# A change to a kernel

A Trainium2 kernel in raw Bass. Each change is traced through the code before it is run; then its result is given, and at the end why.

## The inputs

From the reference program:

~~~python
D_MODEL = 1024
BATCH = 1
SEQ = 512
DEPTH = 2
HEAD_DIM = 64
N_Q_HEADS = 8
N_KV_HEADS = 2
GQA_GROUP = N_Q_HEADS // N_KV_HEADS
WINDOW = 128
ROPE_THETA = 10000.0
RET_HEADS = 4
RET_QK_DIM = 128
RET_V_DIM = 2 * RET_QK_DIM
RET_CHUNK = 128
RET_THETA = 10000.0
D_FF = 4 * D_MODEL
EPS = 1e-6
ATT_Q = N_Q_HEADS * HEAD_DIM
ATT_KV = N_KV_HEADS * HEAD_DIM
RET_QK = RET_HEADS * RET_QK_DIM
RET_V = RET_HEADS * RET_V_DIM
SPLIT_SIZES = (ATT_Q, ATT_KV, ATT_KV, RET_QK, RET_QK, RET_V, RET_V, D_MODEL, D_MODEL)
W_IN = sum(SPLIT_SIZES)
SPLIT_POINTS = tuple(int(v) for v in np.cumsum(SPLIT_SIZES)[:-1])
GRID_W = 64
CTX_LEN = 256
D_MIX = D_MODEL
D_MLSTM = D_MIX // 2
D_NA = D_MIX - D_MLSTM
H_MLSTM = D_MLSTM // HEAD_DIM
H_NA = D_NA // HEAD_DIM
N_GATE = 4 * H_MLSTM
D_IN = 4 * D_MLSTM + 3 * D_NA + N_GATE
MLSTM_CHUNK = 64
NA_ROWS_MAX = 8
NA_COLS = 16
D_FF_2 = 4 * D_MODEL
N_MOD = 6
ROPE_BASE = 10000.0
F_BIAS_LO = 3.0
F_BIAS_HI = 6.0
_drawn_inputs = setup_inputs
def setup_inputs(seed=0):
    out = dict(first_inputs(seed))
    for name, value in second_inputs(seed + 1).items():
        if name != "x":
            out[name + "_2"] = value
    return out
def setup_inputs(seed=0):
    import zlib
    import numpy as np
    out = dict(_drawn_inputs(seed))
    spreads = {}
    factors = {'sinks': 6.938,
     'norm1_g_2': 5.777,
     'mlstm_norm_g_2': 8.0,
     'rpb_2': 8.0,
     'norm2_g_2': 4.381,
     'final_g_2': 2.844}
    for name, (base, spread) in spreads.items():
        noise = np.random.default_rng([zlib.crc32(name.encode()), seed]).standard_normal(out[name].shape)
        drawn = base * np.exp(spread * noise) if base else spread * noise
        out[name] = jnp.asarray(drawn.astype(out[name].dtype))
    for name, factor in factors.items():
        out[name] = (out[name] * factor).astype(out[name].dtype)
    return out
~~~

## The kernel

This version passes the check below. Parts that the changes do not touch are left out, as marked.

~~~python
P = 128
D_MODEL, SEQ, DEPTH = 1024, 512, 2
KT = D_MODEL // P
TT = SEQ // P
D_FF = 4 * D_MODEL
QUARTERS = D_FF // D_MODEL
EPS = 1e-6
HEAD = 64
WINDOW = 128
ATT_HEADS, ATT_GROUPS = 8, 2
ATT_Q, ATT_KV = 512, 128
RET_HEADS, RET_QK, RET_V = 4, 128, 256
CTX = 256
ALL = CTX + SEQ
ST = ALL // P
CT = CTX // P
GRID_W, GRID_ROWS, NA_COLS, NA_ROWS = 64, 8, 16, 8
H2 = 8
NMOD = 6
RING, RAW = 4, 2
# ... lines 21 to 49 left out
    at = np.cumsum([0, ATT_Q, ATT_KV, ATT_KV, RET_HEADS * RET_QK, RET_HEADS * RET_QK,
                    RET_HEADS * RET_V, RET_HEADS * RET_V, D_MODEL])
# ... lines 52 to 64 left out
        rows = np.concatenate(pair)
# ... lines 66 to 120 left out
def hybrid_then_dit(nc, dram, out):
# ... lines 122 to 124 left out
    F, R = mybir.dt.float32, mybir.dt.float32r
    ALU, ACT, AX = mybir.AluOpType, mybir.ActivationFunctionType, mybir.AxisListType
    ds = bass.ds
    KB = 1024
    BASE = 16512
    def sb(name, at, shape, dt=F):
        return nc.alloc_sbuf_tensor_at(name, [P, *shape], dt, offset=BASE + int(at))
    x = sb("x", 0, [KT, SEQ])
    w_raw = sb("w_raw", 24 * KB, [RAW, KT * P])
    w_hi = sb("w_hi", 32 * KB, [RING, KT * P], R)
    w_lo = sb("w_lo", 48 * KB, [RING, KT * P], R)
    h_hi = sb("h_hi", 64 * KB, [KT, SEQ], R)
    h_lo = sb("h_lo", 88 * KB, [KT, SEQ], R)
    CONST = 112 * KB
    c0 = sb("c0", CONST, [3 * P])
    ident, ones, swap_half = c0[:, 0:P], c0[:, P:2 * P], c0[:, 2 * P:3 * P]
# ... lines 141 to 158 left out
    DYN = 135 * KB
# ... lines 160 to 191 left out
    c_hi = sb("c_hi", 64 * KB, [KT, ALL], R)
    c_lo = sb("c_lo", 88 * KB, [KT, ALL], R)
    C2 = 2 * SEQ + 2 * P + GRID_W
    c2 = sb("c2", CONST + 1536, [C2])
    rope_cos, rope_sin = c2[:, 0:SEQ], c2[:, SEQ:2 * SEQ]
    causal = [c2[:, 2 * SEQ:2 * SEQ + P], c2[:, 2 * SEQ + P:2 * SEQ + 2 * P]]
    col_mask = c2[:, 2 * SEQ + 2 * P:C2]
    GATE = CONST + 1536 + 4 * C2
# ... lines 200 to 208 left out
    sq_2 = sb("sq_2", DYN + 48 * KB, [2, ALL])
    hf_2 = sb("hf_2", DYN + 54 * KB, [2, ALL])
    diag_2 = sb("diag_2", DYN + 60 * KB, [ST, P])
    qn = sb("qn", DYN, [4, ALL])
    kn = sb("kn", DYN + 12 * KB, [4, ALL])
# ... lines 214 to 241 stand in the diff
    cx_spill = nc.dram_tensor("cx_spill", [P, KT, CTX], F, kind="Internal").ap()
    m_spill = nc.dram_tensor("m_spill", [2, H2, ALL], F, kind="Internal").ap()
    RET_COL = [0, 512, 896, 1152, 1280]
    ctx = ExitStack()
    with ctx:
        ps = ctx.enter_context(nc.psum_tensor("ps", [P, 8, SEQ], F))
# ... lines 248 to 254 left out
        hi_ready, lo_ready, chunk_used = sem("hi_ready"), sem("lo_ready"), sem("chunk_used")
        bank_read = [sem(f"bank_read{j}") for j in range(RING)]
# ... lines 257 to 277 left out
        units = [(n, g, i) for n in range(TT) for g in range(ATT_GROUPS) for i in range(2)]
        cx_loaded, c2_loaded, xf_done, spilled, reloaded = sem("cx_loaded"), sem("c2_loaded"), sem("xf_done"), sem("spilled"), sem("reloaded")
        mod_ready, gain_ready = sem("mod_ready"), sem("gain_ready")
        z_ready, zrot_ready, ztok_ready, rope_part, rope_2 = sem("z_ready"), sem("zrot_ready"), sem("ztok_ready"), sem("rope_part"), sem("rope_2")
# ... lines 282 to 284 left out
        ns_ready, nsx_done, nsc_done, nmx_done, nneg_ready = sem("ns_ready"), sem("nsx_done"), sem("nsc_done"), sem("nmx_done"), sem("nneg_ready")
        nexp_done, nrec_done, np_ready, npt_ready = sem("nexp_done"), sem("nrec_done"), sem("np_ready"), sem("npt_ready")
        npt_copied, npv_ready, nhi_ready, nlo_ready = sem("npt_copied"), sem("npv_ready"), sem("nhi_ready"), sem("nlo_ready")
# ... lines 288 to 293 left out
        G_VN, G_GATE, G_QM, G_VM, G_OM, G_OUT2, G_UP = 2, 3, 4, 6, 7, 8, 10
        START_2 = DEPTH * G1
        X, C = slice(CTX, ALL), slice(0, CTX)
# ... lines 297 to 303 stand in the diff
            return list(range(t, CT)) if t < CT else list(range(CT)) + list(range(t, ST))
        def gw_layout(first):
            at, runs, where = 0, [[] for _ in range(ST)], {}
# ... lines 307 to 344 left out
        def _(pe):
# ... lines 346 to 405 left out
                def scores(u):
                    n, g, i = units[u]
                    rows = slice(g * HEAD, (g + 1) * HEAD)
                    keys = slice(max(n - 1, 0) * P, (n + 1) * P)
                    wide = keys.stop - keys.start
                    for e in range(2):
                        last = nc.tensor.matmul(ps[:, u % 2, e * 2 * P:e * 2 * P + wide], aq[rows, 2 * i + e, n * P:(n + 1) * P],
                                                ak[rows, keys], start=True, stop=True)
                    last.then_inc(sc_ready, 1)
                def weighted(u):
                    n, g, i = units[u]
                    pe.wait_ge(pt_copied, l * N_ATT + (u + 1))
                    if u >= 2:
                        pe.wait_ge(olo_ready, l * N_ATT + (u - 1))
                    first = 0 if n else 1
                    for b in range(first, 2):
                        last = nc.tensor.matmul(ps[g * HEAD:(g + 1) * HEAD, 4 + u % 2, 0:2 * P],
                                                av[:, n - 1 + b, g * HEAD:(g + 1) * HEAD], pt_sb[:, u % 2, b, :, :],
                                                start=(b == first), stop=(b == 1))
                    last.then_inc(pv_ready, 1)
# ... lines 426 to 542 left out
            def chunk_2(g, j, hi, lo, need_ctx=True, pads=0):
                arrive(g, j, pads)
                for k in range(KT):
                    last = blocks_2(j, k, hi(k), lo(k), need_ctx)
# ... lines 547 to 605 stand in the diff
                for t in range(ST):
                    bank = ps[:, 0, t * P:(t + 1) * P] if t < TT else ps[:, 1, (t - TT) * P:(t - TT + 1) * P]
                    last = nc.tensor.transpose(bank, key_w[:, t * P:(t + 1) * P], ident)
                last.then_inc(key_ready, 1)
                pe.wait_ge(key_copied, L + 1)
                def scores(h):
                    rows = slice(h % 2 * HEAD, h % 2 * HEAD + HEAD)
# ... lines 613 to 622 stand in the diff
                    b = 4 + 2 * (h % 2)
                    pe.wait_ge(mg_ready, L * N_UNITS + (h + 1) * ST)
                    if h >= 2:
# ... lines 626 to 640 left out
                for f in range(4):
                    for t in range(first, ST):
                        bank = ps[:, 2 * f + 1, t * P:(t + 1) * P] if t < CT else ps[:, 2 * f, (t - CT) * P:(t - CT + 1) * P]
# ... lines 644 to 646 left out
            for L in range(DEPTH):
                need_ctx = L + 1 < DEPTH
                first = 0 if need_ctx else CT
                g0 = START_2 + L * G2
                nz = L * 16
# ... lines 652 to 654 left out
                with pe.Fori(0, G_VN) as i:
                    for j in range(RING):
                        normed(g0 + i, j)
# ... lines 658 to 680 stand in the diff
                    pe.wait_ge(bank_read[j], g0 + G_OM + 3)
                mlstm(L, first)
                pe.wait_ge(ylo_ready, L * 4 + 4)
                y_hi = lambda k: ym_hi[:, k, :] if k < 4 else yn_hi[:, k - 4, :]
# ... lines 685 to 703 left out
        def _(act):
            def split(g, j):
                act.wait_ge(chunk_used, g * RING + (j + 1))
                act.wait_ge(raw_ready[j % RAW], g * 32 + 16 * (RING // RAW + 1 + j // RAW))
                nc.scalar.activation(w_hi[:, j, :], w_raw[:, j % RAW, :], ACT.Copy).then_inc(hi_ready, 1)
# ... lines 709 to 839 left out
            def norm_2(n, first, m, L, col, read=None):
                for k in range(KT):
# ... lines 842 to 849 left out
                    nc.scalar.activation(sq_2[:, k % 2, X], x[:, k, :], ACT.Square).then_inc(sq_ready, 1)
                act.wait_ge(sq_used, n * KT + KT)
                nc.scalar.activation(rms[:, 0, first:ST], ps[:, 4, first:ST], ACT.Sqrt, bias=eps[:, 0:1], scale=1.0 / D_MODEL).then_inc(std_ready, 1)
                if m is None:
                    return
                for k in range(KT):
                    act.wait_ge(hf_ready, m * KT + (k + 1))
                    at = L * ADA + col + k
                    if first == 0:
                        nc.scalar.activation(c_hi[:, k, C], hf_2[:, k % 2, C], ACT.Identity, bias=mod[:, 1, at:at + 1])
                    nc.scalar.activation(c_hi[:, k, X], hf_2[:, k % 2, X], ACT.Identity, bias=mod[:, 0, at:at + 1]).then_inc(hhi_ready, 1)
# ... lines 861 to 912 stand in the diff
                nc.scalar.activation(cum_f[f, :], cum_f[f, :], ACT.Exp).then_inc(gate_a, 1)
                act.wait_ge(gate_a, L * 3 + 1)
                nc.scalar.activation(cum_f[f, :], cum_f[f, :], ACT.Ln, bias=ones[f, 0:1]).then_inc(gate_a, 1)
            def gate_rows_end(L):
                act.wait_ge(gate_v, L * 9 + 9)
                for d in range(2):
                    act.dma_start(m_spill[d, :, :], run_m[32 * d:32 * d + H2, :]).then_inc(m_stored, 16)
                nc.scalar.activation(key_w[64:P, :], key_w[64:P, :], ACT.Exp, scale=-1.0).then_inc(gate_a, 1)
            def mlstm(L, first):
                runs, where = gw_layout(first)
                last_row = first * P
# ... lines 924 to 930 stand in the diff
                nc.scalar.activation(key_t[:, 0:TT, :], ps[:, 0, :].rearrange("p (t c) -> p t c", t=TT), ACT.Copy)
                nc.scalar.activation(key_t[:, TT:ST, :], ps[:, 1, 0:CTX].rearrange("p (t c) -> p t c", t=CT), ACT.Copy).then_inc(key_copied, 1)
                act.wait_ge(key_copied, L + 1)
                for h in range(H2):
                    act.wait_ge(m_loaded[h % 2], (L * 4 + h // 2 + 1) * 16)
                    act.wait_ge(mdiag_ready, L * H2 + h + 1)
                    for s in range(ST):
                        for d, t0, t1, at in runs[s]:
                            for a, b in ((t0, s), (s + 1, t1)) if t0 <= s < t1 else ((t0, t1),):
                                if a < b:
                                    last = nc.scalar.activation(gw[:, h % 2, at + (a - t0) * P:at + (b - t0) * P], m_row[:, h % 2, d, a * P:b * P], ACT.Exp,
                                                                bias=key_t[:, s, 32 * d + h:32 * d + h + 1], scale=-1.0)
                            if t0 <= s < t1:
                                one = gw[:, h % 2, at + (s - t0) * P:at + (s - t0 + 1) * P]
# ... lines 945 to 965 left out
            for L in range(DEPTH):
                need_ctx = L + 1 < DEPTH
# ... lines 968 to 971 left out
                act.dma_start(x_spill, x[:, :, :]).then_inc(spilled, 16)
                act.dma_start(cx_spill, cx[:, :, :]).then_inc(spilled, 16)
                for t, dst in enumerate((qn, kn)):
                    for j in range(RING):
                        act.wait_ge(chunk_used, (g0 + t) * RING + (j + 1))
                        nc.scalar.activation(dst[:, j, C], ps[:, 4 + j, 0:CTX], ACT.Copy)
                        nc.scalar.activation(dst[:, j, X], ps[:, j, :], ACT.Copy).then_inc(bank_read[j], 1)
                        split(g0 + t, j)
# ... lines 980 to 1002 stand in the diff
                    nc.scalar.activation(om[:, j, C], ps[:, 4 + j, 0:CTX], ACT.Tanh, scale=0.5)
                    nc.scalar.activation(om[:, j, X], ps[:, j, :], ACT.Tanh, scale=0.5).then_inc(bank_read[j], 1)
                    split(g0 + G_OM, j)
# ... lines 1006 to 1011 left out
                with act.Fori(0, QUARTERS) as q:
                    with act.Fori(0, 2) as i:
                        g = g0 + q * 4 + i + G_UP
                        for j in range(RING):
                            act.wait_ge(chunk_used, g * RING + (j + 1))
# ... lines 1017 to 1027 left out
        def _(dve):
# ... lines 1029 to 1031 left out
            def norm(n):
# ... lines 1033 to 1037 left out
                def lower(k):
                    dve.wait_ge(hhi_ready, n * KT + (k + 1))
                    nc.vector.tensor_tensor(h_lo[:, k, :], tmp[:, k % 2, :], h_hi[:, k, :].bitcast(F), ALU.subtract).then_inc(hlo_ready, 1)
# ... lines 1041 to 1057 left out
            with dve.Fori(0, DEPTH) as l:
# ... lines 1059 to 1205 left out
                with dve.Fori(0, QUARTERS) as q:
# ... lines 1207 to 1224 left out
                    with dve.Fori(0, 2) as i:
                        g = g0 + q * 4 + i + (G_MLP + 2)
                        for j in range(RING):
                            dve.wait_ge(chunk_used, g * RING + (j + 1))
                            one = x[:, ds(i * 4 + j, 1), :].rearrange("p o t -> p (o t)")
# ... lines 1230 to 1244 left out
            def modulated(n, first, m, L, gain, col):
# ... lines 1246 to 1251 left out
                parts = ((C, cx, 1, ps[:, 6, 0:CTX]), (X, x, 0, ps[:, 5, :]))[1 if first else 0:]
                def lower(k):
                    dve.wait_ge(hhi_ready, m * KT + (k + 1))
                    at = L * ADA + col + k
                    for part, stream, v, bank in parts:
                        last = nc.vector.scalar_tensor_tensor(c_lo[:, k, part], hf_2[:, k % 2, part], mod[:, v, at:at + 1],
                                                              c_hi[:, k, part].bitcast(F), ALU.add, ALU.subtract)
                    last.then_inc(hlo_ready, 1)
                for k in range(KT):
                    if k >= 2:
                        dve.wait_ge(hlo_ready, m * KT + (k - 1))
                    for part, stream, v, bank in parts:
                        last = nc.vector.scalar_tensor_tensor(hf_2[:, k % 2, part], stream[:, k, :], gain_2[:, v, k:k + 1], bank, ALU.mult, ALU.mult)
                    last.then_inc(hf_ready, 1)
# ... lines 1266 to 1275 stand in the diff
                dve.wait_ge(gate_v, L * 9 + 1)
                nc.vector.tensor_tensor(cum_f[f, :], cum_f[f, :], gates[f, :], ALU.min).then_inc(gate_v, 1)
            def gate_sums(L):
                fw, bw, both, f = slice(0, 32), slice(32, 64), slice(0, 64), slice(64, P)
                back_c = (bw, slice(CTX - 1, None, -1))
                def scans(dst, first_op, second_op, one, src, step):
                    n = CTX
                    nc.vector.tensor_tensor_scan(dst[fw, :], one(fw, ALL), src[fw, :], 0.0, first_op, second_op)
                    nc.vector.tensor_tensor_scan(dst[bw, C][:, ::-1], one(bw, n), src[bw, C][:, ::-1], 0.0, first_op, second_op).then_inc(gate_v, 1)
                    dve.wait_ge(gate_v, L * 9 + step)
                    nc.vector.tensor_tensor_scan(dst[bw, X][:, ::-1], one(bw, SEQ), src[bw, X][:, ::-1], dst[bw, 0:1], first_op, second_op).then_inc(gate_v, 1)
                    dve.wait_ge(gate_v, L * 9 + step + 1)
                dve.wait_ge(gate_a, L * 3 + 2)
                nc.vector.scalar_tensor_tensor(run_m[both, :], gates[f, :], 0.0, cum_f[f, :], ALU.min, ALU.subtract).then_inc(gate_v, 1)
                dve.wait_ge(gate_v, L * 9 + 3)
                scans(cum_f, ALU.mult, ALU.add, lambda rows, n: ones[rows, 0:1].broadcast_to([32, n]), run_m, 4)
                nc.vector.tensor_tensor(key_w[both, :], gates[both, :], cum_f[both, :], ALU.subtract).then_inc(gate_v, 1)
                dve.wait_ge(gate_v, L * 9 + 6)
# ... lines 1294 to 1317 stand in the diff
                                                ALU.add).then_inc(bias_ready, 1)
# ... lines 1319 to 1328 stand in the diff
                    nc.vector.tensor_reduce(tiny[:, u % 2, 3:4], sn[:, u % 2, 0:wide], AX.X, ALU.max).then_inc(nmx_done, 1)
                    dve.wait_ge(nmx_done, base + (u + 1))
# ... lines 1331 to 1343 stand in the diff
                        dve.wait_ge(mpv_ready, L * H2 + (h - 1))
                    for s in range(first, ST):
                        for d in range(2):
# ... lines 1347 to 1350 left out
                def scored(h):
                    for s in range(ST):
                        n = h * ST + s
                        dve.wait_ge(mw_ready, L * N_UNITS + (n + 1))
                        dve.wait_ge(ms_ready, L * N_UNITS + (n + 1))
# ... lines 1356 to 1411 left out
                def lower(f):
                    dve.wait_ge(yhi_ready, L * 4 + (f + 1))
                    nc.vector.tensor_tensor(ym_lo[:, f, lo:ALL], yu[:, f, lo:ALL], ym_hi[:, f, lo:ALL].bitcast(F), ALU.subtract).then_inc(ylo_ready, 1)
# ... lines 1415 to 1423 left out
            def add_to_stream(g, j, k, at, need_ctx):
                dve.wait_ge(chunk_used, g * RING + (j + 1))
                if need_ctx:
                    one = cx[:, ds(k, 1), :].rearrange("p o t -> p (o t)")
                    nc.vector.scalar_tensor_tensor(one, ps[:, 4 + j, 0:CTX], mod[:, 1, ds(k + at, 1)], one, ALU.mult, ALU.add)
                one = x[:, ds(k, 1), :].rearrange("p o t -> p (o t)")
                nc.vector.scalar_tensor_tensor(one, ps[:, j, :], mod[:, 0, ds(k + at, 1)], one, ALU.mult, ALU.add).then_inc(bank_read[j], 1)
            dve.wait_ge(ada_used, DEPTH * (ADA // 3) + 1)
            for v in range(2):
                nc.vector.tensor_tensor(mod[:, v, :], mod[:, v, :], vec[:, V_BADA:V_BADA + DEPTH * ADA], ALU.add).then_inc(mod_ready, 1)
# ... lines 1434 to 1438 left out
            for L in range(DEPTH):
                need_ctx = L + 1 < DEPTH
                first = 0 if need_ctx else CT
# ... lines 1442 to 1472 stand in the diff
                mlstm(L, first)
                dve.wait_ge(reloaded, (L + 1) * 32)
                with dve.Fori(0, 2) as i:
# ... lines 1476 to 1479 left out
                with dve.Fori(0, QUARTERS) as q:
                    with dve.Fori(0, 2) as i:
                        g = g0 + q * 4 + i + G_UP
                        def hidden_lower_2(j):
                            done = q * KT + i * 4 + ((DEPTH + L) * N_MLP + j + 1)
                            dve.wait_ge(uhi_ready, done)
                            one = (slice(None), ds(i * 4 + j, 1), slice(lo, ALL))
                            nc.vector.tensor_tensor(u2_lo[one].rearrange("p o t -> p (o t)"), hf_2[:, j % 2, lo:ALL],
                                                    u2_hi[one].rearrange("p o t -> p (o t)").bitcast(F), ALU.subtract).then_inc(ulo_ready, 1)
# ... lines 1489 to 1510 left out
    key, query = p[:, None], p[None, :]
# ... lines 1512 to 1559 left out
~~~

## The check

Each version is built for the chip and then run in the instruction-level simulator with its race detector on. The run must end, and the outputs must be finite and agree with the reference within bounds. A version can fail by a data race, a semaphore race, a deadlock, NaN or inf, wrong values, a read of memory that it has not written, or a refusal by the build. The simulator fills memory that was never written with NaN and refuses most reads of bytes that still belong to an earlier tile.

## Change 1, to the kernel above

~~~diff
--- before.py
+++ after.py
@@ -214,28 +214,28 @@
     yn_hi = sb("yn_hi", DYN, [4, ALL], R)
     yn_lo = sb("yn_lo", DYN + 12 * KB, [4, ALL], R)
     vn = sb("vn", DYN + 24 * KB, [ST, H2 * HEAD])
-    bias = sb("bias", DYN + 36 * KB, [2, (2 * NA_ROWS - 2) * GRID_W])
-    sn = sb("sn", DYN + 43 * KB, [2, ALL])
-    pn = sb("pn", DYN + 49 * KB, [2, ALL])
-    zn = sb("zn", DYN + 55 * KB, [2, ALL])
-    qm = sb("qm", DYN + 24 * KB, [4, ALL])
-    km = sb("km", DYN + 36 * KB, [4, ALL])
-    ym_hi = sb("ym_hi", DYN + 24 * KB, [4, ALL], R)
-    ym_lo = sb("ym_lo", DYN + 36 * KB, [4, ALL], R)
-    vm = sb("vm", DYN + 48 * KB, [ST, H2, HEAD + 1])
-    OM = DYN + 48 * KB + 4 * ST * H2 * (HEAD + 1)
-    om = sb("om", OM, [4, ALL])
-    assert OM + 12 * KB <= 207 * KB + 512
+    vm = sb("vm", DYN + 36 * KB, [ST, H2, HEAD + 1])
+    OM = DYN + 36 * KB + 4 * ST * H2 * (HEAD + 1)
+    AFTER = OM + 12 * KB
+    bias = sb("bias", AFTER, [2, (2 * NA_ROWS - 2) * GRID_W])
+    sn = sb("sn", GATE + 3 * KB, [2, ALL])
+    pn = [sb("pn0", AFTER + 7 * KB, [ALL]), sb("pn1", GATE + 9 * KB, [ALL])]
     zm = sb("zm", OM, [2, ALL])
     rope_a = sb("rope_a", OM + 6 * KB, [SEQ])
     rope_b = sb("rope_b", OM + 8 * KB, [SEQ])
+    qm = sb("qm", 0, [4, ALL])
+    km = sb("km", 12 * KB, [4, ALL])
+    om = sb("om", OM, [4, ALL])
+    hs = sb("hs", DYN + 24 * KB, [ST, H2, HEAD])
+    m_row = sb("m_row", AFTER, [2, 2, ALL])
+    hq = sb("hq", AFTER, [ST, H2, HEAD])
+    assert AFTER + 12 * KB <= 207 * KB + 512
     PAIRS = 42
     gw = sb("gw", 64 * KB, [2, PAIRS * P])
-    m_row = sb("m_row", 12 * KB, [2, 2, ALL])
-    hs = sb("hs", 0, [ST, H2, HEAD])
     hb = sb("hb", 106 * KB, [ST, HEAD])
-    hq = sb("hq", 12 * KB, [ST, H2, HEAD])
     yu = sb("yu", 64 * KB, [4, ALL])
+    ym_hi = sb("ym_hi", 76 * KB, [4, ALL], R)
+    ym_lo = sb("ym_lo", 88 * KB, [4, ALL], R)
     u2_hi = sb("u2_hi", DYN, [KT, ALL], R)
     u2_lo = sb("u2_lo", DYN + 24 * KB, [KT, ALL], R)
     x_spill = nc.dram_tensor("x_spill", [P, KT, SEQ], F, kind="Internal").ap()
@@ -297,7 +297,19 @@
         FIRST_MOD = 2 * DEPTH
         N_UNITS = H2 * ST
         def natt_units(need_ctx):
-            return [(h, c, t) for h in range(H2) for c, n in ((0, TT), (1, CT if need_ctx else 0)) for t in range(n)]
+            return [(h, c, t) for c, n in ((0, TT), (1, CT if need_ctx else 0)) for h in range(H2) for t in range(n)]
+        M_TILES = 12
+        def place(u, need_ctx):
+            return u if need_ctx else 3 * (u // 2) + u % 2
+        def tiles_after(u, units, need_ctx, late):
+            after = place(u + 1, need_ctx) if u + 1 < len(units) else 4 * M_TILES + late + 1
+            return [c for c in range(M_TILES) if place(u, need_ctx) <= 4 * c + 3 + late < after]
+        N_FILLS = 2 * H2 * TT + H2 * CT
+        def fills_before(u, units):
+            return sum(1 if c else 2 for h, c, t in units[:u])
+        def group_end(u, units):
+            h, c, t = units[u]
+            return c * H2 + h if t + 1 == (CT if c else TT) else None
         def key_tiles(d, t):
             if d == 0:
                 return list(range(t + 1))
@@ -547,59 +559,94 @@
                 last.then_inc(chunk_used, 1 + pads)
             def normed(g, j, need_ctx=True, pads=0):
                 chunk_2(g, j, lambda k: c_hi[:, k, :], lambda k: c_lo[:, k, :], need_ctx, pads)
-            def to_tokens(j, z, n):
+            def to_tokens(j, n, x_bank, c_bank):
                 pe.wait_ge(z_ready, n + 1)
                 for t in range(ST):
-                    bank = ps[:, 4 + j, t * P:(t + 1) * P] if t < CT else ps[:, j, (t - CT) * P:(t - CT + 1) * P]
-                    last = nc.tensor.transpose(bank, z[:, j % 2, t * P:(t + 1) * P], ident)
+                    bank = ps[:, c_bank, t * P:(t + 1) * P] if t < CT else ps[:, x_bank, (t - CT) * P:(t - CT + 1) * P]
+                    last = nc.tensor.transpose(bank, zm[:, j % 2, t * P:(t + 1) * P], ident)
                 last.then_inc(ztok_ready, 1)
-            def turn(j, n):
-                pe.wait_ge(z_ready, n + 1)
-                nc.tensor.matmul(ps[:, j, :], swap_half, zm[:, j % 2, X], start=True, stop=True).then_inc(zrot_ready, 1)
-            def neighborhood(L, need_ctx):
-                units, base = natt_units(need_ctx), L * N_UNITS
+            def neighborhood(L, need_ctx, g0):
+                units, base, nz = natt_units(need_ctx), L * N_UNITS, L * 16 + 4
                 def scores(u):
                     h, c, t = units[u]
-                    rows, s = slice(h % 2 * HEAD, h % 2 * HEAD + HEAD), 2 * (u % 2)
+                    rows = slice(h % 2 * HEAD, h % 2 * HEAD + HEAD)
                     if u >= 2:
                         pe.wait_ge(nneg_ready, base + (u - 1))
+                    if u >= 1:
+                        pe.wait_ge(nsc_done, base + u)
                     at = (0 if c else CTX) + t * P
                     query = qn[rows, h // 2, at:at + P]
                     if not c:
-                        nc.tensor.matmul(ps[:, s, :], query, kn[rows, h // 2, X], start=True, stop=True)
-                    nc.tensor.matmul(ps[:, s + 1, 0:CTX], query, kn[rows, h // 2, C], start=True, stop=True).then_inc(ns_ready, 1)
-                def by_key(u):
+                        nc.tensor.matmul(ps[:, 3 + u % 2, :], query, kn[rows, h // 2, X], start=True, stop=True)
+                    nc.tensor.matmul(ps[:, 5, 0:CTX], query, kn[rows, h // 2, C], start=True, stop=True).then_inc(ns_ready, 1)
+                def by_key(u, part):
                     h, c, t = units[u]
+                    if part == 0 and c:
+                        return
+                    fills = fills_before(u, units) + (part if not c else 0)
                     pe.wait_ge(np_ready, base + (u + 1))
-                    if u >= 1:
-                        pe.wait_ge(npt_copied, base + u)
-                    if not c:
-                        for s in range(TT):
-                            nc.tensor.transpose(ps[:, 4, s * P:(s + 1) * P], sn[:, u % 2, CTX + s * P:CTX + (s + 1) * P], ident)
-                    for s in range(CT):
-                        last = nc.tensor.transpose(ps[:, 5, s * P:(s + 1) * P], sn[:, u % 2, s * P:(s + 1) * P], ident)
+                    if fills:
+                        pe.wait_ge(npt_copied, L * N_FILLS + fills)
+                    for s in range(TT if part == 0 else CT):
+                        at = s * P + (CTX if part == 0 else 0)
+                        last = nc.tensor.transpose(ps[:, 6, s * P:(s + 1) * P], sn[:, u % 2, at:at + P], ident)
                     last.then_inc(npt_ready, 1)
                 def weighted(u):
                     h, c, t = units[u]
                     rows = slice(h % 2 * HEAD, h % 2 * HEAD + HEAD)
-                    pe.wait_ge(npt_copied, base + (u + 1))
-                    if h >= 1 and (c, t) == (0, 0):
-                        pe.wait_ge(nlo_ready, L * H2 + h)
+                    pe.wait_ge(npt_copied, L * N_FILLS + fills_before(u + 1, units))
+                    if c * H2 + h >= 2 and t == 0:
+                        pe.wait_ge(nlo_ready, L * (2 * H2) + c * H2 + h - 1)
                     keys = CT if c else ST
                     for s in range(keys):
-                        last = nc.tensor.matmul(ps[rows, 6 + c, t * P:(t + 1) * P], vn[:, s, h * HEAD:(h + 1) * HEAD],
-                                                pn[:, u % 2, s * P:(s + 1) * P], start=(s == 0), stop=(s == keys - 1))
+                        last = nc.tensor.matmul(ps[rows, 7, t * P:(t + 1) * P], vn[:, s, h * HEAD:(h + 1) * HEAD],
+                                                pn[u % 2][:, s * P:(s + 1) * P], start=(s == 0), stop=(s == keys - 1))
                     last.then_inc(npv_ready, 1)
+                def parts(c, a, b):
+                    g, j = g0 + G_QM + c // RING, c % RING
+                    if a == 0:
+                        pe.wait_ge(lo_ready, g * RING + j + 1)
+                        pe.wait_ge(bank_read[(j + 2) % RING], g + (3 if j >= 2 else 2))
+                    if a == KT:
+                        pe.wait_ge(bank_read[(j + 3) % RING], g + (3 if j >= 1 else 2))
+                    for i in range(a, b):
+                        k = i % KT
+                        w = slice(k * P, (k + 1) * P)
+                        part, bank = (X, ps[:, c % 2, :]) if i < KT else (C, ps[:, 2, 0:CTX])
+                        nc.tensor.matmul(bank, w_hi[:, j, w], c_hi[:, k, part], start=(k == 0), stop=False)
+                        nc.tensor.matmul(bank, w_hi[:, j, w], c_lo[:, k, part], start=False, stop=False)
+                        last = nc.tensor.matmul(bank, w_lo[:, j, w], c_hi[:, k, part], start=False, stop=(k == KT - 1))
+                    if b == 2 * KT:
+                        last.then_inc(chunk_used, 1)
+                def finish(c):
+                    if c < 2 * RING:
+                        pe.wait_ge(z_ready, nz + c + 1)
+                        nc.tensor.matmul(ps[:, c % 2, :], swap_half, zm[:, c % 2, X], start=True, stop=True).then_inc(zrot_ready, 1)
+                    else:
+                        to_tokens(c, nz + c, c % 2, 2)
                 scores(0)
                 scores(1)
-                for u in range(len(units)):
-                    by_key(u)
-                    if u + 2 < len(units):
-                        scores(u + 2)
-                    if u >= 1:
-                        weighted(u - 1)
+                at = {place(u, need_ctx): u for u in range(len(units))}
+                for c in range(M_TILES):
+                    for q in range(4):
+                        u = at.get(4 * c + q)
+                        parts(c, 4 * q, 4 * q + 2)
+                        if u is not None:
+                            by_key(u, 0)
+                            if u + 2 < len(units):
+                                scores(u + 2)
+                        parts(c, 4 * q + 2, 4 * q + 4)
+                        if u is not None:
+                            by_key(u, 1)
+                            if u >= 1:
+                                weighted(u - 1)
+                        if q == 0 and c:
+                            finish(c - 1)
                 weighted(len(units) - 1)
-                pe.wait_ge(nlo_ready, L * H2 + H2)
+                finish(M_TILES - 1)
+                pe.wait_ge(nlo_ready, L * (2 * H2) + group_end(len(units) - 1, units) + 1)
+                for j in range(RING):
+                    pe.wait_ge(bank_read[j], g0 + G_VM + 3)
             def mlstm(L, first):
                 runs, where = gw_layout(first)
                 pe.wait_ge(gate_a, L * 3 + 3)
@@ -613,10 +660,11 @@
                     for s in range(ST):
                         n = h * ST + s
                         b = 2 * (n % 2)
+                        t0 = max(first, CT if s >= CT else 0)
                         if n >= 2:
                             pe.wait_ge(mg_ready, L * N_UNITS + (n - 1))
                         key = km[rows, h // 2, s * P:(s + 1) * P]
-                        nc.tensor.matmul(ps[:, b, first * P:SEQ], key, qm[rows, h // 2, first * P:SEQ], start=True, stop=True)
+                        nc.tensor.matmul(ps[:, b, t0 * P:SEQ], key, qm[rows, h // 2, t0 * P:SEQ], start=True, stop=True)
                         nc.tensor.matmul(ps[:, b + 1, 0:ALL - SEQ], key, qm[rows, h // 2, SEQ:ALL],
                                          start=True, stop=True).then_inc(ms_ready, 1)
                 def results(h):
@@ -658,23 +706,12 @@
                 for j in range(RING):
                     normed(g0 + G_VN, j)
                     if j > 0:
-                        to_tokens(j - 1, zn, nz + j - 1)
-                to_tokens(3, zn, nz + 3)
+                        to_tokens(j - 1, nz + j - 1, j - 1, 4 + j - 1)
+                to_tokens(3, nz + 3, 3, 7)
                 normed(g0 + G_GATE, 0, pads=3)
                 for j in range(RING):
                     pe.wait_ge(bank_read[j], g0 + G_GATE + 3)
-                neighborhood(L, need_ctx)
-                with pe.Fori(0, 2) as i:
-                    for j in range(RING):
-                        normed(g0 + i + G_QM, j)
-                        if j > 0:
-                            turn(j - 1, i * 4 + (nz + 4 + j - 1))
-                    turn(3, i * 4 + (nz + 7))
-                for j in range(RING):
-                    normed(g0 + G_VM, j)
-                    if j > 0:
-                        to_tokens(j - 1, zm, nz + 12 + j - 1)
-                to_tokens(3, zm, nz + 15)
+                neighborhood(L, need_ctx, g0)
                 for j in range(RING):
                     normed(g0 + G_OM, j)
                 for j in range(RING):
@@ -861,52 +898,64 @@
             def z_slot(g, j):
                 act.wait_ge(chunk_used, g * RING + (j + 1))
                 act.wait_ge(bank_read[(j + 2) % RING], g + (3 if j >= 2 else 2))
-            def copy_out(g, j, z):
+            def copy_out(g, j, x_bank, c_bank):
                 z_slot(g, j)
-                nc.scalar.activation(z[:, j % 2, C], ps[:, 4 + j, 0:CTX], ACT.Copy)
-                nc.scalar.activation(z[:, j % 2, X], ps[:, j, :], ACT.Copy).then_inc(z_ready, 1)
+                nc.scalar.activation(zm[:, j % 2, C], ps[:, c_bank, 0:CTX], ACT.Copy)
+                nc.scalar.activation(zm[:, j % 2, X], ps[:, x_bank, :], ACT.Copy).then_inc(z_ready, 1)
                 split(g, j)
             def load_bias(L, h):
                 act.dma_start(bias[:, h % 2, :], dram["rpb"][L, h, :, :]).then_inc(bias_loaded[h % 2], 16)
-            def neighborhood(L, need_ctx):
+            def neighborhood(L, need_ctx, g0):
                 units, base = natt_units(need_ctx), L * N_UNITS
-                per = len(units) // H2
                 def context_scores(u):
                     act.wait_ge(ns_ready, base + (u + 1))
                     if u >= 2:
-                        act.wait_ge(npt_ready, base + (u - 1))
-                    nc.scalar.activation(sn[:, u % 2, C], ps[:, 2 * (u % 2) + 1, 0:CTX], ACT.Copy, scale=HEAD ** -0.5).then_inc(nsc_done, 1)
+                        act.wait_ge(npt_ready, L * N_FILLS + fills_before(u - 1, units))
+                    nc.scalar.activation(sn[:, u % 2, C], ps[:, 5, 0:CTX], ACT.Copy, scale=HEAD ** -0.5).then_inc(nsc_done, 1)
                 def by_key(u):
-                    act.wait_ge(npt_ready, base + (u + 1))
                     if u >= 2:
                         act.wait_ge(npv_ready, base + (u - 1))
+                    n = L * N_FILLS + fills_before(u, units)
                     if not units[u][1]:
-                        nc.scalar.activation(pn[:, u % 2, X], ps[:, 4, :], ACT.Copy)
-                        nc.scalar.activation(pn[:, u % 2, C], ps[:, 5, 0:CTX], ACT.Copy).then_inc(npt_copied, 1)
-                    else:
-                        nc.scalar.activation(pn[:, u % 2, C], ps[:, 5, 0:CTX], ACT.Copy).then_inc(npt_copied, 1)
-                def upper(h):
+                        act.wait_ge(npt_ready, n + 1)
+                        nc.scalar.activation(pn[u % 2][:, X], ps[:, 6, :], ACT.Copy).then_inc(npt_copied, 1)
+                        n += 1
+                    act.wait_ge(npt_ready, n + 1)
+                    nc.scalar.activation(pn[u % 2][:, C], ps[:, 6, 0:CTX], ACT.Copy).then_inc(npt_copied, 1)
+                def upper(u):
+                    h, c, t = units[u]
                     rows = slice(h % 2 * HEAD, h % 2 * HEAD + HEAD)
-                    act.wait_ge(npv_ready, base + (h + 1) * per)
-                    if need_ctx:
-                        nc.scalar.activation(yn_hi[rows, h // 2, C], ps[rows, 7, 0:CTX], ACT.Copy)
-                    nc.scalar.activation(yn_hi[rows, h // 2, X], ps[rows, 6, :], ACT.Copy).then_inc(nhi_ready, 1)
-                    if h + 2 < H2:
+                    act.wait_ge(npv_ready, base + (u + 1))
+                    part = C if c else X
+                    nc.scalar.activation(yn_hi[rows, h // 2, part], ps[rows, 7, 0:part.stop - part.start], ACT.Copy).then_inc(nhi_ready, 1)
+                    if not c and h + 2 < H2:
                         load_bias(L, h + 2)
+                def take(c):
+                    g, j = g0 + G_QM + c // RING, c % RING
+                    if c >= 2 * RING:
+                        copy_out(g, j, c % 2, 2)
+                        return
+                    z_slot(g, j)
+                    nc.scalar.activation((qm, km)[c // RING][:, j, C], ps[:, 2, 0:CTX], ACT.Copy)
+                    nc.scalar.activation(zm[:, j % 2, X], ps[:, c % 2, :], ACT.Copy).then_inc(z_ready, 1)
+                    split(g, j)
+                act.wait_ge(spilled, (L + 1) * 32)
                 context_scores(0)
                 for u in range(len(units)):
                     wide = CTX if units[u][1] else ALL
-                    if u + 1 < len(units):
-                        context_scores(u + 1)
                     act.wait_ge(nneg_ready, base + (u + 1))
                     nc.scalar.activation(sn[:, u % 2, 0:wide], sn[:, u % 2, 0:wide], ACT.Exp, bias=tiny[:, u % 2, 0:1],
                                          accum_out=tiny[:, u % 2, 1:2]).then_inc(nexp_done, 1)
                     if u >= 1:
                         by_key(u - 1)
-                    if u >= 2 and (u - 1) % per == 0:
-                        upper((u - 2) // per)
+                    if u + 1 < len(units):
+                        context_scores(u + 1)
+                    if u >= 2 and group_end(u - 2, units) is not None:
+                        upper(u - 2)
+                    for c in tiles_after(u, units, need_ctx, 0 if need_ctx else 1):
+                        take(c)
                 by_key(len(units) - 1)
-                upper(H2 - 1)
+                upper(len(units) - 1)
             def gate_rows(L):
                 f = slice(64, P)
                 act.wait_ge(gate_v, L * 9 + 2)
@@ -924,7 +973,6 @@
                 def load_maxima(h):
                     act.dma_start(m_row[:, h % 2, :, :], m_spill[:, h, :].rearrange("d (o t) -> o d t", o=1).broadcast_to([P, 2, ALL])).then_inc(m_loaded[h % 2], 16)
                 act.wait_ge(m_stored, (L + 1) * 32)
-                act.wait_ge(spilled, (L + 1) * 32)
                 load_maxima(0)
                 load_maxima(1)
                 act.wait_ge(key_ready, L + 1)
@@ -980,23 +1028,14 @@
                 load_bias(L, 0)
                 load_bias(L, 1)
                 for j in range(RING):
-                    copy_out(g0 + G_VN, j, zn)
+                    copy_out(g0 + G_VN, j, j, 4 + j)
                 split(g0 + G_GATE, 0)
                 for j in range(1, RING):
                     act.sem_inc(bank_read[j], 1)
                     split(g0 + G_GATE, j)
-                neighborhood(L, need_ctx)
+                neighborhood(L, need_ctx, g0)
                 gate_rows(L)
-                for t, dst in enumerate((qm, km)):
-                    for j in range(RING):
-                        z_slot(g0 + t + G_QM, j)
-                        nc.scalar.activation(dst[:, j, C], ps[:, 4 + j, 0:CTX], ACT.Copy)
-                        nc.scalar.activation(zm[:, j % 2, X], ps[:, j, :], ACT.Copy).then_inc(z_ready, 1)
-                        split(g0 + t + G_QM, j)
-                    if t == 0:
-                        gate_rows_end(L)
-                for j in range(RING):
-                    copy_out(g0 + G_VM, j, zm)
+                gate_rows_end(L)
                 act.wait_ge(bank_read[3], g0 + G_VM + 3)
                 for j in range(RING):
                     act.wait_ge(chunk_used, (g0 + G_OM) * RING + (j + 1))
@@ -1266,10 +1305,13 @@
                     if k >= 1:
                         lower(k - 1)
                 lower(KT - 1)
-            def tokens(g, j, n, dst):
+            def tokens(j, n, dst, x_bank, c_bank):
                 dve.wait_ge(ztok_ready, n + 1)
-                nc.vector.tensor_copy(dst[0], ps[:, 4 + j, 0:CTX].rearrange("p (t d) -> p t d", t=CT))
-                nc.vector.tensor_copy(dst[1], ps[:, j, :].rearrange("p (t d) -> p t d", t=TT)).then_inc(bank_read[j], 1)
+                for one, bank, n in ((dst[0], ps[:, c_bank, 0:CTX], CT), (dst[1], ps[:, x_bank, :], TT)):
+                    form = "p (t d) -> p t d" if len(one.shape) == 3 else "p (t h d) -> p t h d"
+                    more = {} if len(one.shape) == 3 else {"h": 2}
+                    last = nc.vector.tensor_copy(one, bank.rearrange(form, t=n, **more))
+                last.then_inc(bank_read[j], 1)
             def gate_rows(L):
                 f = slice(64, P)
                 nc.vector.tensor_scalar(cum_f[f, :], gates[f, :], -1.0, None, ALU.mult).then_inc(gate_v, 1)
@@ -1294,24 +1336,38 @@
                 same = {ALL: lambda r: key_w[r, :], CTX: lambda r: key_w[r, C][:, ::-1], SEQ: lambda r: key_w[r, X][:, ::-1]}
                 scans(run_m, ALU.max, ALU.max, lambda rows, n: same[n](rows), key_w, 7)
                 nc.vector.tensor_tensor(key_w[f, :], cum_f[both, :], run_m[both, :], ALU.add).then_inc(gate_v, 1)
-            def neighborhood(L, need_ctx):
+            def neighborhood(L, need_ctx, g0):
                 units, base = natt_units(need_ctx), L * N_UNITS
-                per = len(units) // H2
                 def normalised(u):
                     wide = CTX if units[u][1] else ALL
                     dve.wait_ge(nexp_done, base + (u + 1))
                     nc.vector.reciprocal(tiny[:, u % 2, 2:3], tiny[:, u % 2, 1:2]).then_inc(nrec_done, 1)
                     dve.wait_ge(nrec_done, base + (u + 1))
                     nc.vector.tensor_scalar(sn[:, u % 2, 0:wide], sn[:, u % 2, 0:wide], tiny[:, u % 2, 2:3], None, ALU.mult).then_inc(np_ready, 1)
-                def lower(h):
-                    rows = slice(h % 2 * HEAD, h % 2 * HEAD + HEAD)
-                    dve.wait_ge(nhi_ready, L * H2 + (h + 1))
-                    if need_ctx:
-                        nc.vector.tensor_tensor(yn_lo[rows, h // 2, C], ps[rows, 7, 0:CTX], yn_hi[rows, h // 2, C].bitcast(F), ALU.subtract)
-                    nc.vector.tensor_tensor(yn_lo[rows, h // 2, X], ps[rows, 6, :], yn_hi[rows, h // 2, X].bitcast(F), ALU.subtract).then_inc(nlo_ready, 1)
+                def lower(u):
+                    h, c, t = units[u]
+                    rows, part = slice(h % 2 * HEAD, h % 2 * HEAD + HEAD), C if c else X
+                    dve.wait_ge(nhi_ready, L * (2 * H2) + group_end(u, units) + 1)
+                    nc.vector.tensor_tensor(yn_lo[rows, h // 2, part], ps[rows, 7, 0:part.stop - part.start],
+                                            yn_hi[rows, h // 2, part].bitcast(F), ALU.subtract).then_inc(nlo_ready, 1)
+                def take(c):
+                    n, j, g = L * 8 + c, c % RING, g0 + G_QM + c // RING
+                    if c >= 2 * RING:
+                        tokens(j, L * 8 + 4 + j, [vm[:, s, 2 * j:2 * j + 2, 0:HEAD] for s in (slice(0, CT), slice(CT, ST))], c % 2, 2)
+                        return
+                    dve.wait_ge(z_ready, L * 16 + 5 + c)
+                    if n:
+                        dve.wait_ge(rope_2, n)
+                    nc.vector.tensor_tensor(rope_a[:, :], zm[:, j % 2, X], rope_cos, ALU.mult).then_inc(rope_part, 1)
+                    dve.wait_ge(zrot_ready, n + 1)
+                    nc.vector.tensor_tensor(rope_b[:, :], ps[:, c % 2, :], rope_sin, ALU.mult).then_inc(bank_read[j], 1)
+                    dve.wait_ge(rope_part, n + 1)
+                    dve.wait_ge(bank_read[j], g + 3)
+                    nc.vector.tensor_tensor((qm, km)[c // RING][:, j, X], rope_a[:, :], rope_b[:, :], ALU.add).then_inc(rope_2, 1)
+                nc.vector.memset(vm[:, :, :, HEAD:HEAD + 1], 1.0)
                 for u, (h, c, t) in enumerate(units):
                     wide = CTX if c else ALL
-                    if (c, t) == (0, 0):
+                    if c == 0 and t == 0:
                         table = bias[:, h % 2, :].rearrange("p (e k) -> p e k", k=GRID_W)
                         dve.wait_ge(bias_loaded[h % 2], (L * 4 + h // 2 + 1) * 16)
                         nc.vector.tensor_tensor(table, table, col_mask.rearrange("p (o k) -> p o k", o=1).broadcast_to([P, 2 * NA_ROWS - 2, GRID_W]),
@@ -1319,10 +1375,10 @@
                         dve.wait_ge(bias_ready, L * H2 + h + 1)
                     dve.wait_ge(ns_ready, base + (u + 1))
                     if u >= 2:
-                        dve.wait_ge(npt_ready, base + (u - 1))
+                        dve.wait_ge(npt_ready, L * N_FILLS + fills_before(u - 1, units))
                     if not c:
                         at = (NA_ROWS - 2 - 2 * t) * GRID_W
-                        nc.vector.scalar_tensor_tensor(sn[:, u % 2, X], ps[:, 2 * (u % 2), :], HEAD ** -0.5, bias[:, h % 2, at:at + SEQ],
+                        nc.vector.scalar_tensor_tensor(sn[:, u % 2, X], ps[:, 3 + u % 2, :], HEAD ** -0.5, bias[:, h % 2, at:at + SEQ],
                                                        ALU.mult, ALU.add).then_inc(nsx_done, 1)
                         dve.wait_ge(nsx_done, L * (H2 * TT) + h * TT + t + 1)
                     dve.wait_ge(nsc_done, base + (u + 1))
@@ -1331,13 +1387,16 @@
                     nc.vector.tensor_scalar(tiny[:, u % 2, 0:1], tiny[:, u % 2, 3:4], -1.0, None, ALU.mult).then_inc(nneg_ready, 1)
                     if u >= 1:
                         normalised(u - 1)
-                    if u >= 2 and (u - 1) % per == 0:
-                        lower((u - 2) // per)
+                    if u >= 2 and group_end(u - 2, units) is not None:
+                        lower(u - 2)
+                    for i in tiles_after(u, units, need_ctx, 2 if need_ctx else 3):
+                        if i + 1 < M_TILES:
+                            take(i)
                 normalised(len(units) - 1)
-                lower(H2 - 1)
+                take(M_TILES - 1)
+                lower(len(units) - 1)
             def mlstm(L, first):
                 runs, where = gw_layout(first)
-                dve.wait_ge(spilled, (L + 1) * 32)
                 def diagonals(h):
                     dve.wait_ge(m_loaded[h % 2], (L * 4 + h // 2 + 1) * 16)
                     if h >= 2:
@@ -1442,31 +1501,15 @@
                 g0 = START_2 + L * G2
                 modulated(FIRST_MOD + 1 + 2 * L, 0, FIRST_MOD + 2 * L, L, V_N1, 0)
                 for j in range(RING):
-                    tokens(g0 + G_VN, j, L * 8 + j, [vn[:, s, j * P:(j + 1) * P] for s in (slice(0, CT), slice(CT, ST))])
+                    tokens(j, L * 8 + j, [vn[:, s, j * P:(j + 1) * P] for s in (slice(0, CT), slice(CT, ST))], j, 4 + j)
                 dve.wait_ge(chunk_used, (g0 + G_GATE) * RING + 1)
                 b = vec[:, V_BG + L:V_BG + L + 1]
                 nc.vector.tensor_scalar(gates[:, C], ps[:, 4, 0:CTX], b, None, ALU.add)
                 nc.vector.tensor_scalar(gates[:, X], ps[:, 0, :], b, None, ALU.add).then_inc(bank_read[0], 1)
                 dve.wait_ge(bank_read[0], g0 + G_GATE + 3)
+                neighborhood(L, need_ctx, g0)
                 gate_rows(L)
-                neighborhood(L, need_ctx)
                 gate_sums(L)
-                for t, dst in enumerate((qm, km)):
-                    for j in range(RING):
-                        n, g = t * RING + j, g0 + t + G_QM
-                        dve.wait_ge(z_ready, L * 16 + (5 + n))
-                        if L or n:
-                            dve.wait_ge(rope_2, L * 8 + n)
-                        nc.vector.tensor_tensor(rope_a[:, :], zm[:, j % 2, X], rope_cos, ALU.mult).then_inc(rope_part, 1)
-                        dve.wait_ge(zrot_ready, L * 8 + (n + 1))
-                        nc.vector.tensor_tensor(rope_b[:, :], ps[:, j, :], rope_sin, ALU.mult).then_inc(bank_read[j], 1)
-                        dve.wait_ge(rope_part, L * 8 + (n + 1))
-                        dve.wait_ge(bank_read[j], g + 3)
-                        nc.vector.tensor_tensor(dst[:, j, X], rope_a[:, :], rope_b[:, :], ALU.add).then_inc(rope_2, 1)
-                nc.vector.memset(vm[:, :, :, HEAD:HEAD + 1], 1.0)
-                for j in range(RING):
-                    tokens(g0 + G_VM, j, L * 8 + 4 + j,
-                           [vm[:, s, 2 * j:2 * j + 2, 0:HEAD].rearrange("p t h d -> p t h d") for s in (slice(0, CT), slice(CT, ST))])
                 for j in range(RING):
                     dve.wait_ge(bank_read[j], g0 + G_OM + 3)
                     nc.vector.tensor_scalar(om[:, j, :], om[:, j, :], 0.5, 0.5, ALU.mult, ALU.add).then_inc(om_half, 1)
~~~

### Trace

1. The hunks in order.
   - Layout: vm, bias, sn, pn, zm, rope_a/b, qm, km, om, hs, m_row, hq, ym_hi and ym_lo move. zn goes and pn becomes two tensors.
   - Helpers: `natt_units` puts all x units before the context units. `place`, `tiles_after`, `fills_before`, `group_end`, `M_TILES` and `N_FILLS` are new.
   - PE: `neighborhood` interleaves 12 projection tiles (`parts`, `finish`) with the units. X tiles use banks 0/1, context tiles 2, scores 3/4 and 5, transposes 6, results 7. mLSTM scores start at t0. The separate QM/KM/VM loops go.
   - ACT: `take(c)` moves into the unit loop, npt counts per fill, the spilled wait moves earlier, and gate rows move later.
   - DVE: `take`, `tokens` and `lower` change, the spilled wait goes, and `gate_rows` moves after the neighborhood.

2. Space. AFTER is DYN+36 KB+12480 B+12 KB. With DYN at 138240 that gives 138240+36864+12480+12288 = 199872. Adding 12288 gives 212160, and the bound 207 KB+512 is 212480, so 320 bytes remain. bias takes 7168 B, and pn0 follows with 3072 B, ending at 10240 of 12288.

3. Do qm and km over bytes 0 to 24 KB destroy x before it is spilled? ACT runs `act.wait_ge(spilled, (L + 1) * 32)` before any take. DVE writes qm's X half only after z_ready, which ACT raises later still. The removed DVE wait is therefore covered. The reload's own wait is in lines left out.

4. yn_hi shares bytes with qn, and yn_lo with kn. With context units last, does an x result overwrite a context operand? `upper` writes only `part`, which is X for c=0. Context units read qn and kn in C. Within head h, npv_ready of its last unit follows every score read of that head. There is no overlap in time.

5. sn and pn1 lie in the gate area. The new `gate_rows` call follows `lower(len(units) - 1)`, whose nhi_ready follows the last weighted matmul, so sn and pn1 are finished by then. Which gate buffer sits at which offset is in left-out lines 200 to 208.

6. Bank 7 now lets head h+1 be written while head h is read. The rows are 0-63 against 64-127, hence different quadrants, which the Trainium skill's PSUM page says may be accessed together. Reuse of one parity waits on nlo_ready at group−1, which covers group−2. Bank 5 is guarded by nsc_done at base+u. Banks 3/4 are guarded by nneg_ready at base+u−1.

7. Counts. Layer 0 has 32 x units and 16 context units. Fills are 2·32+16 = 80 = N_FILLS. Groups are 16 = 2·H2. z_ready gets 4+12 = 16 per layer. These bases hold for L=1.

8. Does the order hold in layer 0? place(u)=u and ACT takes tile c at u=4c+3.
   - First tile, u=3: PE slot 3 runs `parts(0,12,14)`, by_key(3,0), scores(5), `parts(0,14,16)` with chunk_used, and only then by_key(3,1). by_key(3,0) needs np_ready of unit 3 from DVE iteration 4. That iteration needs context_scores(4), which ACT issues before take(0).
   - Next, finish(0) at slot 4 follows by_key(4,1). Its part-0 copy comes from ACT iteration 5, which needs only nneg of unit 5. DVE reaches take(0) at iteration 5, after normalised(4).
   - Last tile: slot 47 is a context unit. chunk_used for tile 11 comes in `parts(11,14,16)`, before by_key(47,1), so ACT's take(11) can pass and the post-loop by_key(47) follows. DVE's normalised(47) precedes its take(11). Layer 0 completes.

9. Layer 1 has need_ctx False: 32 units, place(u)=3*(u//2)+u%2, and late=1 on ACT.
   - First: tile 0 has 4c+4=4, and place(3)=4, so ACT takes it at u=3. PE raises chunk_used in slot 3, inside unit 2's slot. Part 0 of unit 2 waits only for unit 1's copies, from ACT iteration 2. It proceeds.
   - Middle: tile 1 has 4c+4=8. place(5)=7 and place(6)=9, so u=5. Slot 7 is q=3, where chunk_used precedes by_key(5,1). It proceeds.
   - In the interior, the unit at which ACT takes tile c sits at slot 4c+3 or 4c+4, because neighbouring places differ by at most 2. That unit's part 1 always comes after chunk_used.

10. The tail of layer 1: does that property survive at the last unit? place(31)=3·15+1=46. For u=31 `after` is 4*12+1+1=50, so `46 <= 4*c+4 < 50` gives c=11 (48). ACT runs take(11) inside iteration 31. Tile 11 is in the V group, so it goes `copy_out` → `z_slot` → `act.wait_ge(chunk_used, g * RING + (j + 1))`.

11. PE at c=11, q=2 (slot 46) holds unit 31. The order is parts(11,8,10), by_key(31,0), parts(11,10,12), by_key(31,1), and then slot 47 with parts(11,12,14) and parts(11,14,16). Only the last has `if b == 2 * KT: last.then_inc(chunk_used, 1)`.
    by_key(31,1) has c=0 and part=1, so `fills = fills_before(u, units) + (part if not c else 0)` = 62+1 = 63. PE waits for npt_copied ≥ 80+63 = 143.

12. Who raises npt_copied to 143? Only ACT's `by_key`. After by_key(30) in iteration 31 the count is 80+62=142. The next increment is in `by_key(len(units) - 1)`, which stands after the loop and so after take(11). ACT is a strict FIFO and its wait on chunk_used stands ahead of that copy. PE's queue keeps the final tile's matmuls behind the wait on 143.

13. Could anything else break the cycle? DVE iteration 31 does take(10), which feeds parts(11,8,10), and normalised(31) then supplies np_ready. Unit 31's part-0 transposes therefore do run and raise npt_ready. DVE then stops in take(11), waiting for ztok_ready from finish(11). No other printed increment of chunk_used or npt_copied exists for these counts. PE holds chunk_used and ACT holds npt_copied, each behind the other's wait.

14. Remaining places. The t0 trim in the mLSTM scores leaves out context columns for keys s≥CT. `key_tiles` gives those keys to no t<CT, so nothing needs them. bias, pn0, m_row and hq share AFTER. m_row is loaded after m_stored, which follows DVE's gate work and hence the neighborhood.

15. Weighing: the memory, bank and count changes close on the printed lines. The cycle at unit 31 and tile 11 in the second layer holds on every schedule, since it rests on program order alone. The forecast is a hang in layer 1, with PE waiting on npt_copied 143 and ACT on tile 11's chunk_used.

Verdict before the run: it deadlocks (chance of passing: 3 in 100).

### Result

The version deadlocked.

~~~text
DeadlockException: Deadlock detected!
simulate(): machine quiescent with 53 timeline(s) still parked — deadlock:
  core 0 I-12031: parked on SemWait { wait: SyncWait { sync_type: semaphore, id: 113, ant_name: Some("chunk_used"), wait_mode: sem_ge_imm, wait_value: Some(396), wait_reg: None }, receive_overhead_ns: 4 }
  core 0 I-16178: parked on SemWait { wait: SyncWait { sync_type: semaphore, id: 183, ant_name: Some("ztok_ready"), wait_mode: sem_ge_imm, wait_value: Some(16), wait_reg: None }, receive_overhead_ns: 7 }
  core 0 I-16964: parked on SemWait { wait: SyncWait { sync_type: semaphore, id: 112, ant_name: Some("lo_ready"), wait_mode: sem_ge_reg, wait_value: None, wait_reg: Some("SP_tmp_149") }, receive_overhead_ns: 0 }
[cut]
~~~

## Trying a fix

Steps 10 to 13 found this cycle. chunk_used 396 = 98·4+4 is ACT's wait for tile 11; ztok_ready 16 = 8+4+3+1 is DVE's `take(11)`. The `lo_ready` value is unprinted; the message is cut. ACT must finish `by_key(31)` before taking tile 11.

~~~diff
--- before.py
+++ after.py
@@ -954,6 +954,8 @@
                         upper(u - 2)
                     for c in tiles_after(u, units, need_ctx, 0 if need_ctx else 1):
-                        take(c)
+                        if c + 1 < M_TILES:
+                            take(c)
                 by_key(len(units) - 1)
+                take(M_TILES - 1)
                 upper(len(units) - 1)
             def gate_rows(L):
~~~

ACT's part-0 copy raises npt_copied to 143, so PE finishes slot 46 and tile 11. ACT's part-1 copy and `take(11)` then release `weighted(31)` and `finish(11)`. Layer 0 also closes, because `by_key(47, 1)` follows tile 11's matmuls and needs no take of it. Counts and space stay the same, and DVE already has this order. The main risk is an earlier fault hidden in layer 1's later code, much of which is left out. Chance of passing: 88 in 100.

The patched version passed the check.

The pass confirms that the cycle is gone and that none of the layer 1 faults feared in the forecast shows; the patched version was not run on a chip. The patch cures the fault. In layer 0, where the old order completed, it gives up taking tile 11 before the last copy. "ACT must finish `by_key(31)`" is too strong: only its first copy has to come before `take(11)`. The 98 in "98·4+4" rests on left-out lines. The lines of the message that are shown hold no wait on npt_copied; PE's half of the cycle rests on the printed code and on the pass of the patch.

## Why change 1 failed

On in-order queues, ACT may wait for a tile only after making the copies that PE needs before that tile's end. The code's program order decides it, with what the Trainium skill's PSUM page says of ScalarE's strict FIFO. Before the change the QM, KM and VM projections ran after all units of their layer, so none of that layer's unit copies stood behind a wait on their chunk_used. A chip would hang too (not run).

The trace in hindsight. The forecast was right, by the true cause. Steps 10 to 12 decided it, and their numbers recount correctly.

Two side remarks are false, both harmless. Step 8, "needs only nneg of unit 5": `by_key(4)` there also waits for npt_ready and for npv_ready at base+3. Step 9, "waits only for unit 1's copies": `by_key(2, 0)` also waits for np_ready at base+3.

Step 5 rested on left-out offsets for the gate buffers, and step 3 left the reload's wait unseen. The patched version's pass settles within the simulator that the moved buffers, bank sharing and counts raise no fault there. No second fault showed.

To carry over. When work is interleaved by a slot formula on in-order queues, check the last unit of every variant separately: if its slot lies before the last tile's final part, a consumer's wait on that tile must come after the copies the producer needs before it can finish that tile.
